# A change to a kernel

A Trainium2 kernel in Tile. Each change is traced through the code before it is run; then its result is given, and at the end why.

## The inputs

From the reference program:

~~~python
D_MODEL = 1024
BATCH = 1
SEQ = 512
DEPTH = 1
EPS = 1e-6
A_GROUPS = 8
A_GROUP_DIM = D_MODEL // A_GROUPS
A_WIDTH = A_GROUPS * A_GROUP_DIM
CHUNK = 128
B_HEADS = 8
B_HEAD_DIM = D_MODEL // 16
B_V_DIM = 2 * B_HEAD_DIM
QK_WIDTH = B_HEADS * 2 * B_HEAD_DIM
B_WIDTH = B_HEADS * B_V_DIM
Q_BLOCK = 128
IN_COLS = 2 * A_WIDTH + 2 * QK_WIDTH + B_WIDTH
N_GROUPS = 4
EXPERTS_PER_GROUP = 8
N_EXPERTS = N_GROUPS * EXPERTS_PER_GROUP
TOP_K = 2
D_EXPERT = D_MODEL // 4
MOE_BLOCK = 128
CHUNK_2 = 64
SB_BLOCK = 128
DN_HEADS = 4
DN_DK = 128
DN_DV = 128
DN_CONV = 4
SB_HEADS = 8
SB_DH = 64
DN_WIDTH = DN_HEADS * DN_DV
SB_WIDTH = SB_HEADS * SB_DH
N_BRANCH = 2
A_QKV1 = 2 * DN_HEADS * DN_DK + DN_WIDTH
A_Z1 = A_QKV1 + DN_WIDTH
A_B1 = A_Z1 + DN_HEADS
A_A1 = A_B1 + DN_HEADS
B_QKV1 = A_A1 + 3 * SB_WIDTH
B_Z1 = B_QKV1 + SB_WIDTH
G1 = B_Z1 + N_BRANCH * D_MODEL
PROJ_WIDTH = G1
_drawn_inputs = setup_inputs
def setup_inputs(seed=0):
    out = dict(first_inputs(seed))
    for name, value in second_inputs(seed + 1).items():
        if name != "x":
            out[name + "_2"] = value
    return out
def setup_inputs(seed=0):
    import zlib
    import numpy as np
    out = dict(_drawn_inputs(seed))
    spreads = {}
    factors = {'v_norm_g': 3.841,
     'b_s': 3.051,
     'q_norm_g': 4.395,
     'k_norm_g': 2.943,
     'lambda_k1': 5.281,
     'lambda_q2': 5.657,
     'sub_norm_g': 4.047,
     'b_gate': 3.865,
     'b_rg': 6.009,
     'b_re': 4.889,
     'norm_gain_2': 5.877,
     'b_gate_2': 8.0,
     'dn_out_gain_2': 8.0,
     'sb_q_gain_2': 8.0,
     'sb_k_gain_2': 8.0}
    for name, (base, spread) in spreads.items():
        noise = np.random.default_rng([zlib.crc32(name.encode()), seed]).standard_normal(out[name].shape)
        drawn = base * np.exp(spread * noise) if base else spread * noise
        out[name] = __import__('jax').numpy.asarray(drawn.astype(out[name].dtype))
    for name, factor in factors.items():
        out[name] = (out[name] * factor).astype(out[name].dtype)
    return out
~~~

## The kernel

This version passes the check below. Parts that the changes do not touch are left out, as marked.

~~~python
import math
from contextlib import ExitStack, nullcontext
import concourse.bass as bass
import concourse.tile as tile
from concourse import mybir
from concourse._compat import with_exitstack
from concourse.masks import make_identity
F = mybir.dt.float32
R = mybir.dt.float32r
I32 = mybir.dt.int32
BF = mybir.dt.bfloat16
AF = mybir.ActivationFunctionType
OP = mybir.AluOpType
AX = mybir.AxisListType
PSUM = bass.MemoryType.PSUM
P = 128
EPS = 1e-6
NEG = -1.0e30
class Ctx:
    pass
def rsqrt_newton(K, out, src, scale, n, tag):
    nc = K.nc
    v = K.sm.tile([P, n], F, name=f"rv_{tag}", tag=f"rv{tag}")
    y = K.sm.tile([P, n], F, name=f"ry_{tag}", tag=f"ry{tag}")
    t = K.sm.tile([P, n], F, name=f"rt_{tag}", tag=f"rt{tag}")
    nc.vector.tensor_scalar(v, src, scale, EPS, op0=OP.mult, op1=OP.add)
    ti = t.bitcast(I32)
    nc.vector.tensor_scalar(ti, v.bitcast(I32), 1, None, op0=OP.logical_shift_right)
    nc.vector.tensor_scalar(y.bitcast(I32), ti, -1.0, float(0x5F3759DF), op0=OP.mult, op1=OP.add)
    for it in range(3):
        nc.vector.scalar_tensor_tensor(t, y, -0.5, y, op0=OP.mult, op1=OP.mult)
        nc.vector.tensor_mul(t, t, v)
        dst = out if it == 2 else y
        nc.vector.scalar_tensor_tensor(dst, t, 1.5, y, op0=OP.add, op1=OP.mult)
def split_scaled(K, H, L, src, gain):
    K.nc.scalar.activation(H, src, AF.Copy, scale=gain)
    K.nc.vector.scalar_tensor_tensor(L, src, gain, H.bitcast(F), op0=OP.mult, op1=OP.subtract)
def split_plain(K, H, L, src):
    K.nc.scalar.copy(H, src)
    K.nc.vector.tensor_sub(L, src, H.bitcast(F))
# ... lines 41 to 43 left out
        raw = K.wp.tile([P, 4, width], F, name=f"raw_{name}_{q}", tag="raw", bufs=K.nraw)
# ... lines 45 to 47 left out
def dense(K, xs, W, n0, nk, evac, name, stationary="x", width=512):
    nc = K.nc
    raws = load_w(K, W, n0, width, nk, name)
    acc = [K.psd.tile([P, 512], F, name=f"acc_{name}_{t}", tag="acc") for t in range(4)]
    for k in range(0, nk, 2):
        wH = K.wp.tile([P, 2, width], R, name=f"wH_{name}_{k}", tag="wH", bufs=K.nwh)
        wL = K.wp.tile([P, 2, width], R, name=f"wL_{name}_{k}", tag="wL", bufs=K.nwh)
        split_plain(K, wH, wL, raws[k // 4][:, k % 4:k % 4 + 2])
        for kk in range(2):
            d = k + kk
            H, L = xs(d)
            for t in range(4):
                ts = slice(t * P, t * P + P)
                s, e = d == 0, d == nk - 1
                if stationary == "x":
                    nc.tensor.matmul(acc[t][:, :width], H[:, ts], wH[:, kk], start=s, stop=False)
                    nc.tensor.matmul(acc[t][:, :width], H[:, ts], wL[:, kk], start=False, stop=False)
                    nc.tensor.matmul(acc[t][:, :width], L[:, ts], wH[:, kk], start=False, stop=e)
                else:
                    nc.tensor.matmul(acc[t], wH[:, kk, ts], H, start=s, stop=False)
                    nc.tensor.matmul(acc[t], wH[:, kk, ts], L, start=False, stop=False)
                    nc.tensor.matmul(acc[t], wL[:, kk, ts], H, start=False, stop=e)
    for t in range(4):
        evac(t, acc[t])
def transpose_x(K, x, rcol, gcol, hs, name):
    nc = K.nc
    src = [K.t8.tile([P, 4, 512], F, name=f"xn_{name}{n}", tag="t8") for n in range(2)]
# ... lines 75 to 77 left out
    for d in range(8):
        ps = K.psb.tile([P, 512], F, name=f"psT_{name}_{d}", tag="b", bufs=3)
        for t in range(4):
            nc.tensor.transpose(ps[:, t * P:t * P + P], src[d // 4][:, t, (d % 4) * P:(d % 4) * P + P], K.ident)
        H, L = hs(d)
        split_scaled(K, H, L, ps, gcol[:, d:d + 1])
def row_rms(K, src, out, name):
    nc = K.nc
    ss = K.sm.tile([P, 4, 2], F, name=f"ss_{name}", tag="ss")
    for t in range(4):
        for half in range(2):
            junk = K.sp.tile([P, 512], F, name=f"junk_{name}_{half}_{t}", tag="junk", bufs=2)
# ... lines 90 to 103 left out
        K.c_off[key] = (cols, off)
        off += n
    ps = K.psb.tile([P, P], F, name=f"ps_cc{name}", tag="b", bufs=3)
    nc.tensor.transpose(ps, rows, K.ident)
    nc.vector.tensor_copy(cols, ps)
def consts_early(K, I):
    K.ident = K.cp.tile([P, P], F, name="ident")
    make_identity(K.nc, K.ident)
    K.c_off = {}
# ... lines 113 to 115 left out
    K.cc = colf
# ... lines 117 to 129 left out
def first_attention(K, I, hs, filler):
# ... lines 131 to 133 left out
    for j, nm in enumerate(("lambda_q1", "lambda_k1", "lambda_q2", "lambda_k2")):
# ... lines 135 to 138 left out
    nc.vector.tensor_reduce(ls, lp, axis=AX.X, op=OP.add)
# ... lines 140 to 144 left out
    base = K.cp.tile([P, 512], F, name="alibi")
    nc.vector.tensor_copy(base, base_i)
    nc.gpsimd.affine_select(out=base, in_=base, pattern=[[-1, 512]], base=384, channel_multiplier=1,
                            compare_op=OP.is_ge, fill=NEG)
    K.o_tok = []
    def load_half(hh):
        tok = {}
        ssq = {}
        for nm, n0 in (("q", 2048), ("k", 3072)):
            T = K.t8.tile([P, 4, 512], F, name=f"{nm}tok{hh}", tag="t8")
            ss = K.sm.tile([P, 4, 8], F, name=f"ss{nm}{hh}")
            def ev(t, acc, T=T, ss=ss, nm=nm):
                nc.scalar.copy(T[:, t], acc)
                junk = K.sp.tile([P, 512], F, name=f"jk{nm}{hh}{t}", tag="junk", bufs=2)
# ... lines 159 to 161 left out
            r = K.sm.tile([P, 32], F, name=f"r{nm}{hh}")
            rsqrt_newton(K, r, ss.rearrange("p a b -> p (a b)"), 1.0 / 64, 32, f"{nm}{hh}")
            for t in range(4):
                v = T[:, t].rearrange("p (g d) -> p g d", d=64)
                nc.vector.tensor_mul(v, v, r[:, 8 * t:8 * t + 8].unsqueeze(2).to_broadcast((P, 8, 64)))
            tok[nm] = T
        V = K.t8.tile([P, 4, 512], F, name=f"vtok{hh}", tag="t8")
        def evv(t, acc):
            if t % 2:
                nc.scalar.copy(V[:, t], acc)
            else:
# ... lines 173 to 179 stand in the diff
        for i, (src, g) in enumerate(((Q, "gq"), (Kt, "gk"))):
            ps = K.psb.tile([P, 512], F, name=f"psqk{h}_{i}", tag="b", bufs=3)
            for t in range(4):
                nc.tensor.transpose(ps[:, t * P:t * P + P], src[:, t, cs], K.ident)
            split_scaled(K, qk[:, 2 * i], qk[:, 2 * i + 1], ps, K.cc(g))
        bias = K.sp.tile([P, 512], F, name=f"bias{h}", tag="bias", bufs=2)
        nc.vector.tensor_scalar_mul(bias, base, 2.0 ** -(h + 1))
        s = K.sp.tile([P, 2, 1280], F, name=f"s{h}", tag="s", bufs=2)
        mx = K.sm.tile([P, 4, 2], F, name=f"mx{h}", tag="mx", bufs=2)
        sums = K.sm.tile([P, 2, 4], F, name=f"sums{h}", tag="sums", bufs=2)
        offs = [0, 128, 384, 768]
        for b in range(4):
            Ln = P * (b + 1)
            for c in range(2):
                rs = slice(64 * c, 64 * c + 64)
# ... lines 195 to 197 left out
                nc.tensor.matmul(ps[:, :Ln], qk[rs, 0, bs], qk[rs, 3, :Ln], start=False, stop=False)
                nc.tensor.matmul(ps[:, :Ln], qk[rs, 1, bs], qk[rs, 2, :Ln], start=False, stop=True)
                nc.vector.tensor_tensor_reduce(
                    out=s[:, c, offs[b]:offs[b] + Ln], in0=ps[:, :Ln], in1=bias[:, 512 - Ln:],
                    op0=OP.add, op1=OP.max, scale=1.0, scalar=-3.0e38, accum_out=mx[:, b, c:c + 1])
        nc.vector.tensor_scalar_mul(mx, mx, -1.0)
        for b in range(4):
            for c in range(2):
                sl = s[:, c, offs[b]:offs[b] + P * (b + 1)]
                nc.scalar.activation(sl, sl, AF.Exp, bias=mx[:, b, c:c + 1], accum_out=sums[:, c, b:b + 1])
        rec = K.sm.tile([P, 2, 4], F, name=f"rec{h}", tag="rec", bufs=2)
# ... lines 209 to 214 stand in the diff
            nc.vector.scalar_tensor_tensor(s[:, 0, sl], s[:, 1, sl], coef[:, b:b + 1], s[:, 0, sl],
                                           op0=OP.mult, op1=OP.add)
            pst = K.psb.tile([P, 4, P], F, name=f"psaT{h}_{b}", tag="b", bufs=3)
            for kb in range(b + 1):
                nc.tensor.transpose(pst[:, kb], s[:, 0, offs[b] + kb * P:offs[b] + kb * P + P], K.ident)
            aT = K.sp.tile([P, 4, P], F, name=f"aT{h}_{b}", tag="aT", bufs=2)
            if b % 2:
                nc.scalar.copy(aT[:, :b + 1], pst[:, :b + 1])
            else:
                nc.vector.tensor_copy(aT[:, :b + 1], pst[:, :b + 1])
            for kb in range(b + 1):
                nc.tensor.matmul(pso[:, b], aT[:, kb], V[:, kb, cs], start=(kb == 0), stop=(kb == b))
        nc.vector.tensor_mul(O[:, :, cs], pso, rec[:, 0].unsqueeze(2).to_broadcast((P, 4, P)))
    def finish(hh, O):
        ss = K.sm.tile([P, 4, 4], F, name=f"sso{hh}")
        for t in range(4):
            junk = K.sp.tile([P, 512], F, name=f"jo{hh}{t}", tag="jo", bufs=1)
# ... lines 232 to 238 left out
    def yb_half(hh, O):
        H = K.t8.tile([P, 4, 512], R, name=f"ybH{hh}", tag="t8")
        L = K.t8.tile([P, 4, 512], R, name=f"ybL{hh}", tag="t8")
        for j in range(4):
            ps = K.psb.tile([P, 512], F, name=f"psyb{hh}{j}", tag="b", bufs=3)
            for t in range(4):
                nc.tensor.transpose(ps[:, t * P:t * P + P], O[:, t, j * P:j * P + P], K.ident)
            split_scaled(K, H[:, j], L[:, j], ps, K.cc("gsub"))
        return H, L
    halves = []
    tok = load_half(0)
    for hh in range(2):
        p0 = K.tc.cur_priority
        if hh == 0:
            nxt = load_half(1)
        else:
            nxt = filler()
# ... lines 256 to 263 stand in the diff
    return halves, nxt
def gate_values(K, I, hs):
    nc = K.nc
    Vs = []
    for n in range(2):
        V = K.t8.tile([P, 4, 512], F, name=f"va{n}", tag="t8")
        ss = K.sm.tile([P, 4, 4], F, name=f"ssva{n}")
        def ev(t, acc):
            nc.scalar.copy(V[:, t], acc)
            junk = K.sp.tile([P, 512], F, name=f"jva{n}{t}", tag="junk", bufs=2)
            nc.scalar.activation(junk, acc, AF.Square)
            nc.vector.tensor_reduce(ss[:, t], junk.rearrange("p (g d) -> p g d", d=P), axis=AX.X, op=OP.add)
        dense(K, hs, I["w_in"][0], 1024 + 512 * n, 8, ev, f"va{n}")
        r = K.sm.tile([P, 16], F, name=f"rva{n}")
        rsqrt_newton(K, r, ss.rearrange("p a b -> p (a b)"), 1.0 / P, 16, f"va{n}")
        for t in range(4):
            v = V[:, t].rearrange("p (g d) -> p g d", d=P)
            nc.vector.tensor_mul(v, v, bcast3(r[:, 4 * t:4 * t + 4], P))
        Vs.append(V)
    return Vs
# ... lines 284 to 291 stand in the diff
        for g in range(4):
            nc.tensor.transpose(ps[:, g], wb[:, 0, 4 * q + g], K.ident)
        nc.scalar.copy(wsT[:, 4 * q:4 * q + 4], ps)
    nc.gpsimd.affine_select(out=wsT, in_=wsT, pattern=[[0, 8], [1, P]], base=0, channel_multiplier=-1,
                            compare_op=OP.is_ge, fill=0.0)
    ya = []
    for n in range(2):
        z = K.sp.tile([P, 4, 512], F, name=f"z{n}", tag="s", bufs=2)
        for gg in range(4):
# ... lines 301 to 307 left out
        H = K.t8.tile([P, 4, 512], R, name=f"yaH{n}", tag="t8")
        L = K.t8.tile([P, 4, 512], R, name=f"yaL{n}", tag="t8")
# ... lines 310 to 333 left out
def split_merged(K, ms, bkey):
    out = []
    for n in range(2):
        H = K.t8.tile([P, 4, 512], R, name=f"mH_{bkey}{n}", tag="t8")
        L = K.t8.tile([P, 4, 512], R, name=f"mL_{bkey}{n}", tag="t8")
# ... lines 339 to 344 left out
def first_block(K, I, dbg):
    nc = K.nc
    xs = []
    xr = I["x"][0].rearrange("(t p) d -> p t d", p=P)
    for half in range(2):
        t = K.t8.tile([P, 4, 512], F, name=f"x{half}", tag="t8")
# ... lines 351 to 357 left out
    for half in range(2):
        h.append((K.t8.tile([P, 4, 512], R, name=f"hH{half}", tag="t8"),
                  K.t8.tile([P, 4, 512], R, name=f"hL{half}", tag="t8")))
    hs = sel(h)
# ... lines 362 to 368 left out
        for br, (ys, Wu) in enumerate(((ya, "w_up_a"), (yb, "w_up_b"))):
# ... lines 370 to 374 left out
def out_and_logits(K, I, m, xr):
# ... lines 376 to 378 left out
    nc.scalar.dma_start(wr[:, :, 4:36], I["w_re"][0].rearrange("(c p) n -> p c n", p=P))
    nc.vector.tensor_mul(wr, wr, bcast3(K.cc("g2", 0, 8), 36))
    K.br = K.cp.tile([P, 36], F, name="br")
    nc.scalar.dma_start(K.br[:, 0:4], I["b_rg"].to_broadcast((P, 4)))
    nc.scalar.dma_start(K.br[:, 4:36], I["b_re"].to_broadcast((P, 32)))
    K.g2b = K.t8r.tile([P, 1024], F, name="g2b", tag="t8r")
    nc.scalar.dma_start(K.g2b, I["norm2_g"].to_broadcast((P, 1024)))
    K.h2d = K.dp.tile([512, 1024], F, name="x1d")
    K.ss2 = K.sm.tile([P, 4, 2], F, name="ss_n2")
# ... lines 388 to 394 stand in the diff
            dense(K, sel(m), I["w_out"][0], 512 * n, 8, ev, f"o1{n}")
        xT = K.t8.tile([P, 4, 512], F, name=f"x1T{n}", tag="t8")
        for d in range(4):
            ps = K.psb.tile([P, 512], F, name=f"psx1T{n}{d}", tag="b", bufs=3)
            for t in range(4):
                nc.tensor.transpose(ps[:, t * P:t * P + P], xo[:, t, d * P:d * P + P], K.ident)
            if d % 2:
                nc.scalar.copy(xT[:, d], ps)
            else:
                nc.vector.tensor_copy(xT[:, d], ps)
        for t in range(4):
            junk = K.sp.tile([P, 512], F, name=f"jn2{n}{t}", tag="jo", bufs=1)
# ... lines 407 to 416 left out
        K.lgh = lgh
# ... lines 418 to 420 left out
def router(K):
# ... lines 422 to 440 left out
    V = nc.vector
# ... lines 442 to 451 left out
        V.tensor_reduce(mx, src, axis=AX.X, op=OP.max)
        V.tensor_tensor(oh, src, bc(mx.unsqueeze(2), (4, n)), op=OP.is_equal)
        V.tensor_mul(oh, oh, bc(jf[:, :n].unsqueeze(1), (4, n)))
        fi = tmp(4)
        V.tensor_reduce(fi, oh, axis=AX.X, op=OP.min)
        V.tensor_tensor(oh, oh, bc(fi.unsqueeze(2), (4, n)), op=OP.is_equal)
# ... lines 458 to 463 left out
    V.tensor_reduce(gate, eg, axis=AX.X, op=OP.add)
# ... lines 465 to 473 left out
    V.scalar_tensor_tensor(le8b, oh1, NEG, le8, op0=OP.mult, op1=OP.add)
# ... lines 475 to 481 left out
    K.cw = K.cp.tile([P, 2, 4], F, name="cw")
# ... lines 483 to 497 left out
    nc.gpsimd.affine_select(out=U[:, 0], in_=U[:, 0], pattern=[[1, P]], base=0, channel_multiplier=-1,
                            compare_op=OP.is_gt, fill=0.0)
# ... lines 500 to 505 left out
    K.mxi = K.cp.tile([P, 1], I32, name="mxi")
    V.tensor_copy(K.mxi, mxc)
    K.posm = K.cp.tile([P, 4, 32], F, name="posm")
# ... lines 509 to 516 left out
    K.mh = K.cp.tile([P, 2], F, name="mh")
    V.tensor_scalar(K.mh[:, 0:1], pf, 64.0, None, op0=OP.is_lt)
    V.tensor_scalar(K.mh[:, 1:2], pf, 64.0, None, op0=OP.is_ge)
    K.Cb = K.cp.tile([P, 4, 16, 7], BF, name="Cb")
# ... lines 521 to 530 left out
    K.slot = K.cp.tile([P, P], F, name="slot")
# ... lines 532 to 534 left out
    K.gi = K.cp.tile([P, 16], I32, name="gi")
    K.ti = K.cp.tile([P, 16], I32, name="ti")
    K.rs = K.cp.tile([P, 16], F, name="rslot")
# ... lines 538 to 550 left out
    V = K.nc.vector
# ... lines 552 to 561 left out
def moe_weights(K, I, e, dyn=False):
# ... lines 563 to 566 left out
        nm = "d"
# ... lines 568 to 570 left out
        nm = str(e)
    w13 = []
    for q in range(2):
        t = K.t8.tile([P, 4, 512], F, name=f"w13_{nm}_{q}", tag="t8")
# ... lines 575 to 579 left out
        w2 = K.wp.tile([P, 2, 1024], F, name=f"w2_{nm}", tag="raw", bufs=K.nraw)
    else:
        w2 = K.t8.tile([P, 2, 1024], F, name=f"w2_{nm}", tag="t8")
# ... lines 583 to 585 left out
    K.nc.gpsimd.indirect_dma_start(out=G, out_offset=None, in_=K.h2d[:, :],
                                   in_offset=bass.IndirectOffsetOnAxis(ap=idx, axis=0),
                                   bounds_check=511, oob_is_err=False)
def scatter_rows(K, Y, idx):
    K.nc.gpsimd.indirect_dma_start(out=K.yd[:, :], out_offset=bass.IndirectOffsetOnAxis(ap=idx, axis=0),
                                   in_=Y, in_offset=None, bounds_check=1023, oob_is_err=False)
def pack_rows(K, G, rs, nm):
    nc = K.nc
    nc.vector.scalar_tensor_tensor(G, G, rs, K.g2b, op0=OP.mult, op1=OP.mult)
    S = K.sp.tile([P, 8, 2, 2, 64], R, name=f"S{nm}", tag="s", bufs=2)
    for q in range(2):
        ps = K.psb.tile([P, 4, 2, 64], F, name=f"psG{nm}{q}", tag="b", bufs=3)
# ... lines 598 to 603 left out
def expert_in(K, S, js, w13, nm):
    nc = K.nc
    acc = [K.psd.tile([P, 512], F, name=f"acc_e{nm}{j}", tag="acc") for j in js]
    for k in range(0, 8, 2):
        wH = K.wp.tile([P, 2, 512], R, name=f"ewH{nm}_{k}", tag="wH", bufs=K.nwh)
        wL = K.wp.tile([P, 2, 512], R, name=f"ewL{nm}_{k}", tag="wL", bufs=K.nwh)
        split_plain(K, wH, wL, w13[k // 4][:, k % 4:k % 4 + 2])
        for kk in range(2):
            d = k + kk
            for a, j in zip(acc, js):
                st = S[:, d, j].rearrange("p a b -> p (a b)")
# ... lines 615 to 617 left out
    for a, j in zip(acc, js):
        pre = K.sp.tile([P, 512], F, name=f"pre{nm}{j}", tag="bias", bufs=2)
# ... lines 620 to 623 left out
        th = K.sp.tile([P, 2, 64], F, name=f"th{nm}{j}", tag="th", bufs=2)
# ... lines 625 to 635 left out
def moe(K, I, x1):
# ... lines 637 to 639 left out
    K.yd = K.dp.tile([1024, 1024], F, name="yd")
    K.JJ = K.cp.tile([P, 64], F, name="JJ")
# ... lines 642 to 648 left out
    def out_tiles(nm):
        po = [K.psd.tile([P, 512], F, name=f"po{nm}_{n}", tag="acc") for n in range(2)]
        Y = K.sp.tile([P, 1024], F, name=f"Y{nm}", tag="aT", bufs=2)
        return po, Y
    for k in range(16):
        G = G2[:, k % 2]
        gather_rows(K, G, K.gi[:, k:k + 1])
        S = pack_rows(K, G, K.rs[:, k:k + 1], str(k))
        po, Y = None, None
# ... lines 658 to 663 left out
        po, Y = out_tiles(str(k))
# ... lines 665 to 668 left out
    for n in range(2):
        xo = K.t8.tile([P, 4, 512], F, name=f"x2_{n}", tag="t8")
# ... lines 671 to 675 left out
        y = K.t8.tile([P, 2, 1024], F, name=f"yl{t}", tag="t8")
# ... lines 677 to 682 left out
def overflow(K, I, G, out_tiles, finish):
# ... lines 684 to 691 left out
    with tc.If(rv > 64):
        roff = K.cp.tile([P, 1], F, name="roff")
        nc.vector.memset(roff, -64.0)
        with tc.For_i(0, 4) as r:
            with tc.For_i(0, 32) as e:
# ... lines 697 to 699 left out
                C = K.sp.tile([P, 4, 7], BF, name="ovC", tag="ovC", bufs=1)
# ... lines 701 to 714 left out
                rs = K.sm.tile([P, 1], F, name="ovrs")
                slot_index(K, sb, gi, ti, rs, 1, "ov")
                gather_rows(K, G, gi)
                S = pack_rows(K, G, rs, "ov")
                w13, w2 = moe_weights(K, I, e, dyn=True)
                hid = expert_in(K, S, [0, 1], w13, "ov")
                po, Y = out_tiles("ov")
# ... lines 722 to 725 left out
def consts2(K):
    nc = K.nc
    c = K.cp
    K.ones = c.tile([P, P], F, name="ones")
    nc.gpsimd.memset(K.ones, 1.0)
    K.uinc = c.tile([P, P], F, name="uinc")
    nc.gpsimd.affine_select(out=K.uinc, in_=K.ones, pattern=[[1, P]], base=0, channel_multiplier=-1,
                            compare_op=OP.is_ge, fill=0.0)
    up = K.sp.tile([P, P], F, name="upper", tag="junk", bufs=2)
    nc.vector.tensor_sub(up, K.uinc, K.ident)
    K.lmask = c.tile([P, 8, P], F, name="lmask")
# ... lines 737 to 742 left out
    for lb in range(7):
        nc.vector.scalar_tensor_tensor(K.lmask[:, lb], xf, float(2 ** lb), up, op0=OP.is_ge, op1=OP.mult)
    for lb in range(6):
        nc.vector.tensor_sub(K.lmask[:, lb], K.lmask[:, lb], K.lmask[:, lb + 1])
    ps = K.psb.tile([P, P], F, name="ps_m1", tag="b", bufs=3)
    nc.tensor.transpose(ps, K.lmask[:, 0], K.ident)
    nc.vector.tensor_copy(K.lmask[:, 7], ps)
    K.ntri = c.tile([P, 2, P], R, name="ntri")
# ... lines 751 to 754 left out
def bcast3(a, n):
    return a.unsqueeze(2).to_broadcast((P, a.shape[1], n))
def delta_inputs(K, I, hs, W):
    nc = K.nc
    tok = {}
    ss = K.sm.tile([P, 2, 4, 4], F, name="ssqk")
    for ti, nm in enumerate(("k", "q", "v")):
# ... lines 762 to 764 left out
        T = K.t8.tile([P, 4, 512], F, name=f"tok2{nm}", tag="t8")
        def ev(h, acc, nm=nm, U=U, T=T, col0=col0, ti=ti):
            j0 = col0 // P + h
            y = K.sp.tile([P, 512], F, name=f"cv{nm}{h}", tag="cv", bufs=2)
            th = K.sp.tile([P, 512], F, name=f"cth{nm}{h}", tag="cth", bufs=2)
# ... lines 770 to 786 left out
        tok[nm] = T
# ... lines 788 to 792 left out
def delta_gates(K, I, BA):
# ... lines 794 to 805 left out
    nc.scalar.activation(l, l, AF.Exp, scale=-1.0)
    nc.scalar.activation(l, l, AF.Ln, bias=1.0)
# ... lines 808 to 811 left out
    ps = K.psb.tile([P, 2, 16], F, name="psgc", tag="b", bufs=3)
    nc.tensor.matmul(ps[:, 0], K.uinc, gf, start=True, stop=True)
    nc.tensor.matmul(ps[:, 1], K.ones, gf, start=True, stop=True)
    gc = K.sm.tile([P, 2, 16], F, name="gc")
    nc.vector.tensor_copy(gc, ps)
    ex = K.sm.tile([P, 3, 16], F, name="gex")
    nc.vector.tensor_copy(ex[:, 0:2], gc)
    nc.vector.tensor_sub(ex[:, 2], gc[:, 1], gc[:, 0])
    nc.scalar.activation(ex, ex, AF.Exp)
# ... lines 821 to 827 stand in the diff
    def v4(a):
        return a[:, t].rearrange("p (h d) -> p h d", d=P)
    kn, qn, vn = v4(tok["k"]), v4(tok["q"]), v4(tok["v"])
    nc.vector.tensor_mul(kn, kn, bcast3(r[:, 0, s4], P))
    nc.vector.tensor_mul(qn, qn, bcast3(r[:, 1, s4], P))
    nc.vector.tensor_mul(vn, vn, bcast3(beta[:, s4], P))
    kT = K.sp.tile([P, 4, P], F, name=f"kT{t}", tag="kT", bufs=2)
    for src, dst in ((kn, kT), (qn, qT[:, t])):
        ps = K.psb.tile([P, 4, P], F, name=f"pskT{t}", tag="b", bufs=3)
# ... lines 837 to 839 left out
    kbe = K.sp.tile([P, 4, P], F, name=f"kbe{t}", tag="kbe", bufs=2)
# ... lines 841 to 844 left out
    DL = K.sp.tile([P, 4, P], F, name=f"DL{t}", tag="cv", bufs=2)
    DU = K.sp.tile([P, 4, P], F, name=f"DU{t}", tag="cth", bufs=2)
# ... lines 847 to 849 left out
    nc.scalar.activation(DL, DL, AF.Exp, scale=-1.0)
    nc.scalar.activation(DU, DU, AF.Exp)
    nc.gpsimd.affine_select(out=DL, in_=DL, pattern=[[0, 4], [-1, P]], base=0, channel_multiplier=1,
                            compare_op=OP.is_gt, fill=0.0)
    nc.gpsimd.affine_select(out=DU, in_=DU, pattern=[[0, 4], [1, P]], base=0, channel_multiplier=-1,
                            compare_op=OP.is_ge, fill=0.0)
# ... lines 856 to 861 left out
    W5 = K.sp.tile([P, 5, 4, P], F, name=f"W5{t}", tag="s", bufs=2)
    MT, T, Tt, C, X = (W5[:, i] for i in range(5))
    for h in range(4):
        nc.scalar.activation(X[:, h], pk[:, h], AF.Copy, scale=beta[:, 4 * t + h:4 * t + h + 1])
    nc.vector.tensor_mul(X, X, DL)
    nc.vector.tensor_mul(kqT[:, t], pq, DU)
    pm = K.psb.tile([P, 4, P], F, name=f"psMT{t}", tag="b", bufs=3)
    for h in range(4):
        nc.tensor.transpose(pm[:, h], X[:, h], K.ident)
    nc.scalar.copy(MT, pm)
    def mb(i):
        return K.lmask[:, i:i + 1].to_broadcast((P, 4, P))
    idb = K.ident.unsqueeze(1).to_broadcast((P, 4, P))
    nc.vector.tensor_mul(T, X, mb(7))
# ... lines 876 to 896 stand in the diff
    nc.scalar.copy(vn, pu)
    pw = K.psb.tile([P, 4, P], F, name=f"psw{t}", tag="b", bufs=3)
# ... lines 899 to 905 stand in the diff
    S = None
    for t in range(4):
        u = tok["v"][:, t].rearrange("p (h d) -> p h d", d=P)
        kd = tok["k"][:, t].rearrange("p (h d) -> p h d", d=P)
        Ot = O[:, t].rearrange("p (h d) -> p h d", d=P)
        if t:
            pw = K.psb.tile([P, 4, P], F, name=f"psws{t}", tag="b", bufs=3)
            for h in range(4):
                nc.tensor.matmul(pw[:, h], wT[:, t, h], S[:, h], start=True, stop=True)
            nc.vector.tensor_sub(u, u, pw)
            pq = K.psb.tile([P, 4, P], F, name=f"psqs{t}", tag="b", bufs=3)
            for h in range(4):
                nc.tensor.matmul(pq[:, h], qT[:, t, h], S[:, h], start=True, stop=True)
            for h in range(4):
                nc.scalar.activation(Ot[:, h], pq[:, h], AF.Copy, scale=ex[:, 0, 4 * t + h:4 * t + h + 1])
        po = K.psb.tile([P, 4, P], F, name=f"pso2{t}", tag="b", bufs=3)
        for h in range(4):
            nc.tensor.matmul(po[:, h], kqT[:, t, h], u[:, h], start=True, stop=True)
        if t:
            nc.vector.tensor_add(Ot, Ot, po)
        else:
            nc.scalar.copy(Ot, po)
        if t < 3:
            pS = K.psb.tile([P, 4, P], F, name=f"psS{t}", tag="b", bufs=3)
            for h in range(4):
                nc.tensor.matmul(pS[:, h], kd[:, h], u[:, h], start=True, stop=True)
            Sn = K.sp.tile([P, 4, P], F, name=f"S2{t}", tag="kT", bufs=2)
            if t:
                for h in range(4):
                    nc.vector.scalar_tensor_tensor(Sn[:, h], S[:, h], ex[:, 1, 4 * t + h:4 * t + h + 1], pS[:, h],
                                                   op0=OP.mult, op1=OP.add)
            else:
                nc.vector.tensor_copy(Sn, pS)
# ... lines 939 to 945 stand in the diff
        ps = K.psb.tile([P, 512], F, name=f"psqkb{c2}_{i}", tag="b", bufs=3)
# ... lines 947 to 1002 stand in the diff
    r3 = K.sm.tile([P, 4], F, name="r3")
    row_rms(K, x2, r3, "n3")
    for n in range(2):
        nc.sync.dma_start(x2d.rearrange("(t p) d -> p t d", p=P)[:, :, 512 * n:512 * n + 512], x2[n])
    h = []
    for half in range(2):
        h.append((K.t8.tile([P, 4, 512], R, name=f"h3H{half}", tag="t8"),
                  K.t8.tile([P, 4, 512], R, name=f"h3L{half}", tag="t8")))
    hs = sel(h)
    transpose_x(K, x2, r3, K.cc("g3", 0, 8), hs, "h3")
    tok, r = delta_inputs(K, I, hs, W)
# ... lines 1014 to 1016 left out
    def sq(i, t, src):
        junk = K.sp.tile([P, 512], F, name=f"jb{i}{t}", tag="junk", bufs=2)
        nc.scalar.activation(junk, src, AF.Square)
        nc.vector.tensor_reduce(ssb[:, i, t], junk.rearrange("p (g d) -> p g d", d=64), axis=AX.X, op=OP.add)
    Q = K.t8.tile([P, 4, 512], F, name="qbtok", tag="t8")
    def evA(t, acc):
        nc.vector.tensor_copy(BA[:, t], acc[:, 0:8])
        nc.scalar.copy(Q[:, t, 0:252], acc[:, 8:260])
    def evB(t, acc):
        nc.scalar.copy(Q[:, t, 252:512], acc[:, 0:260])
        sq(0, t, Q[:, t])
# ... lines 1028 to 1036 stand in the diff
        sq(1, t, acc)
    dense(K, hs, W, 2568, 8, evK, "kb")
    V = K.t8.tile([P, 4, 512], F, name="vbtok", tag="t8")
    dense(K, hs, W, 3080, 8, lambda t, acc: nc.scalar.copy(V[:, t], acc), "vb")
    rb = K.sm.tile([P, 2, 32], F, name="rb2")
    rsqrt_newton(K, rb.rearrange("p a b -> p (a b)"), ssb.rearrange("p a t h -> p (a t h)"), 1.0 / 64, 64, "b2")
    for i, T in enumerate((Q, Kt)):
# ... lines 1044 to 1061 stand in the diff
            if t % 2:
                nc.scalar.copy(Z[:, t], acc)
            else:
# ... lines 1065 to 1085 stand in the diff
        with after(K):
            nc.scalar.activation(th, z[:, t], AF.Tanh, scale=0.5)
        nc.vector.scalar_tensor_tensor(z[:, t], th, 1.0, z[:, t], op0=OP.add, op1=OP.mult)
    for hd in range(4):
        silu2(za, hd)
        nc.vector.tensor_mul(za[:, hd], oT[:, hd], za[:, hd])
# ... lines 1092 to 1099 stand in the diff
            nc.vector.tensor_scalar(g[:, t], g[:, t], 0.5, 0.5, op0=OP.mult, op1=OP.add)
    ys = []
    for nm, z in (("oa", za), ("ob", zb)):
        H = K.t8.tile([P, 4, 512], R, name=f"{nm}H", tag="t8")
        L = K.t8.tile([P, 4, 512], R, name=f"{nm}L", tag="t8")
        for t in range(0, 4, 2):
            split_plain(K, H[:, t:t + 2], L[:, t:t + 2], z[:, t:t + 2])
        ys.append((H, L))
    ms = []
    for n in range(2):
        m = K.sp.tile([P, 4, 512], F, name=f"m2{n}", tag="s", bufs=2)
        for br in range(2):
            if (n, br) not in gates:
                gates[n, br] = gate_unit(K, hs, W, 4104, "bg2", n, br, K.t8, "t8")
            up_unit(K, sel([ys[br]]), I[("w_up_a_2", "w_up_b_2")[br]][0], 4, gates[n, br], m, "bg2", n, br)
        ms.append(m)
    m = split_merged(K, ms, "bg2")
# ... lines 1117 to 1123 stand in the diff
        out.append(xo)
    return out
@with_exitstack
def body(ctx: ExitStack, tc, I, O, dbg=None):
    K = Ctx()
    K.tc, K.nc = tc, tc.nc
    nc = tc.nc
    K.nraw, K.nwh = 2, 2
    K.act_mark = None
    K.cp = ctx.enter_context(tc.tile_pool(name="cp", bufs=1))
    K.wp = ctx.enter_context(tc.tile_pool(name="wp", bufs=2))
    K.t8 = ctx.enter_context(tc.tile_pool(name="t8", bufs=12))
    K.t8r = ctx.enter_context(tc.tile_pool(name="t8r", bufs=2))
    K.psd = ctx.enter_context(tc.tile_pool(name="psd", bufs=4, space=PSUM))
    K.psb = ctx.enter_context(tc.tile_pool(name="psb", bufs=3, space=PSUM))
    K.dp = ctx.enter_context(tc.tile_pool(name="dp", bufs=1, space=bass.MemoryType.DRAM))
    def tok(ap):
        return ap.rearrange("(t p) d -> p t d", p=P)
    def load(name):
        xs = []
        for n in range(2):
            xo = K.t8.tile([P, 4, 512], F, name=f"ld{n}", tag="t8")
# ... lines 1146 to 1151 left out
    with ExitStack() as s1:
        K.sm = s1.enter_context(tc.tile_pool(name="sm", bufs=1))
        K.sp = s1.enter_context(tc.tile_pool(name="sp", bufs=2))
# ... lines 1155 to 1166 left out
    K.sm = ctx.enter_context(tc.tile_pool(name="sm2", bufs=1))
    K.sp = ctx.enter_context(tc.tile_pool(name="sp2", bufs=2))
    x2d = K.dp.tile([512, 1024], F, name="x2d")
# ... lines 1170 to 1190 left out
~~~

## The check

Each version is built for the chip and then run in the instruction-level simulator with its race detector on. The run must end, and the outputs must be finite and agree with the reference within bounds. A version can fail by a data race, a semaphore race, a deadlock, NaN or inf, wrong values, a read of memory that it has not written, or a refusal by the build. The simulator fills memory that was never written with NaN and refuses most reads of bytes that still belong to an earlier tile. Tile gives a tile its slot at its first write; tiles of one tag take their slots in the order in which the code first writes them, while other ready work may be reordered; a deadlock over slots is found when the kernel is built.

## Change 1, to the kernel above

~~~diff
--- before.py
+++ after.py
@@ -173,7 +173,7 @@
                 nc.vector.tensor_copy(V[:, t], acc)
         dense(K, hs, w_in, 4096 + 512 * hh, 8, evv, f"v{hh}")
         return tok["q"], tok["k"], V
-    def head(hh, j, Q, Kt, V, O):
+    def scores(hh, j, Q, Kt):
         h = 4 * hh + j
         cs = slice(j * P, j * P + P)
         qk = K.t8r.tile([P, 4, 512], R, name=f"qkT{h}", tag="t8r")
@@ -209,6 +209,9 @@
         nc.vector.reciprocal(rec, sums)
         coef = K.sm.tile([P, 4], F, name=f"coef{h}", tag="coef", bufs=2)
         nc.vector.scalar_tensor_tensor(coef, sums[:, 0], nlam, rec[:, 1], op0=OP.mult, op1=OP.mult)
+        return h, cs, s, rec, coef, offs
+    def mix(st, V, O):
+        h, cs, s, rec, coef, offs = st
         pso = K.psb.tile([P, 4, P], F, name=f"pso{h}", tag="ob", bufs=1)
         for b in range(4):
             sl = slice(offs[b], offs[b] + P * (b + 1))
@@ -256,8 +259,12 @@
         p1 = K.tc.cur_priority
         with K.tc.high_priority(offset=p1 - p0):
             O = K.t8.tile([P, 4, 512], F, name=f"otok{hh}", tag="t8")
+            st = scores(hh, 0, tok[0], tok[1])
             for j in range(4):
-                head(hh, j, *tok, O)
+                cur = st
+                if j < 3:
+                    st = scores(hh, j + 1, tok[0], tok[1])
+                mix(cur, tok[2], O)
             finish(hh, O)
             halves.append(yb_half(hh, O))
         tok = nxt
@@ -284,8 +291,8 @@
 def gating(K, I, hs, Vs):
     nc = K.nc
     wb = K.t8r.tile([P, 2, 8, P], F, name="wsbs", tag="t8r")
-    nc.sync.dma_start(wb[:, 0], I["w_s"][0].rearrange("g t s -> t g s"))
-    nc.sync.dma_start(wb[:, 1], I["b_s"].to_broadcast((P, 8, P)))
+    nc.gpsimd.dma_start(wb[:, 0], I["w_s"][0].rearrange("g t s -> t g s"))
+    nc.gpsimd.dma_start(wb[:, 1], I["b_s"].to_broadcast((P, 8, P)))
     wsT = K.t8r.tile([P, 8, P], F, name="wsT", tag="t8r")
     for q in range(2):
         ps = K.psb.tile([P, 4, P], F, name=f"pswsT{q}", tag="b", bufs=3)
@@ -388,7 +395,7 @@
     x1, K.lgh = [], []
     for n in range(2):
         xo = K.t8.tile([P, 4, 512], F, name=f"x1_{n}", tag="t8")
-        nc.sync.dma_start(xo, xr[:, :, 512 * n:512 * n + 512])
+        nc.gpsimd.dma_start(xo, xr[:, :, 512 * n:512 * n + 512])
         if m is not None:
             def ev(t, acc):
                 nc.vector.tensor_add(xo[:, t], acc, xo[:, t])
@@ -821,7 +828,7 @@
     be = K.sm.tile([P, 16], F, name="bexp")
     nc.vector.tensor_mul(be, beta.rearrange("p t h -> p (t h)"), ex[:, 0])
     return beta.rearrange("p t h -> p (t h)"), g, gc, ex, be
-def delta_chunk(K, t, tok, r, dg, qT, wT, kqT):
+def delta_prep(K, t, tok, r, dg, qT, kqT):
     nc = K.nc
     beta, g, gc, ex, be = dg
     s4 = slice(4 * t, 4 * t + 4)
@@ -876,21 +883,29 @@
     nc.vector.tensor_sub(T, idb, T)
     nc.vector.tensor_mul(Tt, MT, mb(0))
     nc.vector.tensor_sub(Tt, idb, Tt)
-    for lb in range(1, 7):
-        nc.vector.tensor_mul(C, MT, mb(lb))
-        px = K.psb.tile([P, 4, P], F, name=f"psX{t}_{lb}", tag="b", bufs=3)
+    return dict(t=t, W5=W5, kn=kn, vn=vn, kbe=kbe, ekd=ex[:, 2, s4])
+def delta_level(K, st, lb):
+    nc = K.nc
+    t = st["t"]
+    MT, T, Tt, C, X = (st["W5"][:, i] for i in range(5))
+    nc.vector.tensor_mul(C, MT, K.lmask[:, lb:lb + 1].to_broadcast((P, 4, P)))
+    px = K.psb.tile([P, 4, P], F, name=f"psX{t}_{lb}", tag="b", bufs=3)
+    for h in range(4):
+        nc.tensor.matmul(px[:, h], C[:, h], T[:, h], start=True, stop=True)
+    nc.scalar.copy(X, px)
+    p1 = K.psb.tile([P, 4, P], F, name=f"psTt{t}_{lb}", tag="b", bufs=3)
+    for h in range(4):
+        nc.tensor.matmul(p1[:, h], X[:, h], Tt[:, h], start=True, stop=True)
+    if lb < 6:
+        p2 = K.psb.tile([P, 4, P], F, name=f"psT{t}_{lb}", tag="b", bufs=3)
         for h in range(4):
-            nc.tensor.matmul(px[:, h], C[:, h], T[:, h], start=True, stop=True)
-        nc.scalar.copy(X, px)
-        p1 = K.psb.tile([P, 4, P], F, name=f"psTt{t}_{lb}", tag="b", bufs=3)
-        for h in range(4):
-            nc.tensor.matmul(p1[:, h], X[:, h], Tt[:, h], start=True, stop=True)
-        if lb < 6:
-            p2 = K.psb.tile([P, 4, P], F, name=f"psT{t}_{lb}", tag="b", bufs=3)
-            for h in range(4):
-                nc.tensor.matmul(p2[:, h], Tt[:, h], X[:, h], start=True, stop=True)
-            nc.vector.tensor_sub(T, T, p2)
-        nc.vector.tensor_sub(Tt, Tt, p1)
+            nc.tensor.matmul(p2[:, h], Tt[:, h], X[:, h], start=True, stop=True)
+        nc.vector.tensor_sub(T, T, p2)
+    nc.vector.tensor_sub(Tt, Tt, p1)
+def delta_apply(K, st, wT):
+    nc = K.nc
+    t = st["t"]
+    Tt, vn, kbe = st["W5"][:, 2], st["vn"], st["kbe"]
     pu = K.psb.tile([P, 4, P], F, name=f"psu{t}", tag="b", bufs=3)
     for h in range(4):
         nc.tensor.matmul(pu[:, h], Tt[:, h], vn[:, h], start=True, stop=True)
@@ -899,7 +914,7 @@
     for h in range(4):
         nc.tensor.matmul(pw[:, h], kbe[:, h], Tt[:, h], start=True, stop=True)
     nc.scalar.copy(wT[:, t], pw)
-    nc.vector.tensor_mul(kn, kn, bcast3(ex[:, 2, s4], P))
+    nc.vector.tensor_mul(st["kn"], st["kn"], bcast3(st["ekd"], P))
 def delta_scan(K, tok, dg, qT, wT, kqT, O):
     nc = K.nc
     ex = dg[3]
@@ -939,7 +954,8 @@
             S = Sn
 def after(K):
     return K.tc.issue_after(K.act_mark.ins) if K.act_mark is not None else nullcontext()
-def stick_head_pair(K, c2, Q, Kt, V):
+OFFS = [0, 512, 896, 1152]
+def stick_qk(K, c2, Q, Kt):
     nc = K.nc
     qk = K.t8r.tile([P, 4, 512], R, name=f"qkbT{c2}", tag="t8r")
     for i, (src, gk) in enumerate(((Q, "gsq"), (Kt, "gsk"))):
@@ -947,56 +963,74 @@
         for t in range(4):
             nc.tensor.transpose(ps[:, t * P:t * P + P], src[:, t, c2 * P:c2 * P + P], K.ident)
         split_scaled(K, qk[:, 2 * i], qk[:, 2 * i + 1], ps, K.cc(gk))
-    po = K.psb.tile([P, 512], F, name=f"psob{c2}", tag="ob", bufs=1)
-    offs = [0, 512, 896, 1152]
-    for hh in range(2):
-        h = 2 * c2 + hh
-        rs = slice(64 * hh, 64 * hh + 64)
-        HL = K.sp.tile([P, 2, 1280], R, name=f"spHL{h}", tag="s", bufs=2)
-        LS = K.sp.tile([P, 1280], F, name=f"LS{h}", tag="kbe", bufs=2)
-        for kb in range(4):
-            n = 512 - P * kb
-            o = slice(offs[kb], offs[kb] + n)
-            ks, qs = slice(kb * P, kb * P + P), slice(kb * P, 512)
-            pz = K.psb.tile([P, 512], F, name=f"psz{h}_{kb}", tag="b", bufs=3)
-            z = pz[:, :n]
-            nc.tensor.matmul(z, qk[rs, 2, ks], qk[rs, 0, qs], start=True, stop=False)
-            nc.tensor.matmul(z, qk[rs, 2, ks], qk[rs, 1, qs], start=False, stop=False)
-            nc.tensor.matmul(z, qk[rs, 3, ks], qk[rs, 0, qs], start=False, stop=True)
-            l = K.sp.tile([P, 512], F, name=f"l{h}_{kb}", tag="cv", bufs=2)[:, :n]
-            sp = K.sp.tile([P, 512], F, name=f"sp{h}_{kb}", tag="cth", bufs=2)[:, :n]
-            ab = nc.scalar.activation(l, z, AF.Abs)
-            if h == 0 and kb == 0:
-                with K.tc.issue_after(ab.ins):
-                    K.act_mark = nc.scalar.preload_act_table_set("natural_log_exp_and_others")
-            with after(K):
-                nc.scalar.activation(l, l, AF.Exp, scale=-1.0)
-            nc.scalar.activation(l, l, AF.Ln, bias=1.0)
-            nc.vector.scalar_tensor_tensor(sp, z, 0.0, l, op0=OP.max, op1=OP.add)
-            nc.vector.scalar_tensor_tensor(LS[:, o], z, 0.0, l, op0=OP.min, op1=OP.subtract)
-            nc.gpsimd.affine_select(out=sp[:, :P], in_=sp[:, :P], pattern=[[1, P]], base=0, channel_multiplier=-1,
-                                    compare_op=OP.is_gt, fill=0.0)
-            split_plain(K, HL[:, 0, o], HL[:, 1, o], sp)
-        for kb in range(4):
-            n = 512 - P * kb
-            o = slice(offs[kb], offs[kb] + n)
-            pr = K.psb.tile([P, 512], F, name=f"psr{h}_{kb}", tag="b", bufs=3)
+    return qk
+def stick_keep(K, h, qk):
+    nc = K.nc
+    hh = h % 2
+    rs = slice(64 * hh, 64 * hh + 64)
+    HL = K.sp.tile([P, 2, 1280], R, name=f"spHL{h}", tag="s", bufs=2)
+    LS = K.sp.tile([P, 1280], F, name=f"LS{h}", tag="kbe", bufs=2)
+    for kb in range(4):
+        n = 512 - P * kb
+        o = slice(OFFS[kb], OFFS[kb] + n)
+        ks, qs = slice(kb * P, kb * P + P), slice(kb * P, 512)
+        pz = K.psb.tile([P, 512], F, name=f"psz{h}_{kb}", tag="b", bufs=3)
+        z = pz[:, :n]
+        nc.tensor.matmul(z, qk[rs, 2, ks], qk[rs, 0, qs], start=True, stop=False)
+        nc.tensor.matmul(z, qk[rs, 2, ks], qk[rs, 1, qs], start=False, stop=False)
+        nc.tensor.matmul(z, qk[rs, 3, ks], qk[rs, 0, qs], start=False, stop=True)
+        l = K.sp.tile([P, 512], F, name=f"l{h}_{kb}", tag="cv", bufs=2)[:, :n]
+        sp = K.sp.tile([P, 512], F, name=f"sp{h}_{kb}", tag="cth", bufs=2)[:, :n]
+        ab = nc.scalar.activation(l, z, AF.Abs)
+        if h == 0 and kb == 0:
+            with K.tc.issue_after(ab.ins):
+                K.act_mark = nc.scalar.preload_act_table_set("natural_log_exp_and_others")
+        with after(K):
+            nc.scalar.activation(l, l, AF.Exp, scale=-1.0)
+        nc.scalar.activation(l, l, AF.Ln, bias=1.0)
+        nc.vector.scalar_tensor_tensor(sp, z, 0.0, l, op0=OP.max, op1=OP.add)
+        nc.vector.scalar_tensor_tensor(LS[:, o], z, 0.0, l, op0=OP.min, op1=OP.subtract)
+        nc.gpsimd.affine_select(out=sp[:, :P], in_=sp[:, :P], pattern=[[1, P]], base=0, channel_multiplier=-1,
+                                compare_op=OP.is_gt, fill=0.0)
+        split_plain(K, HL[:, 0, o], HL[:, 1, o], sp)
+    return HL, LS
+def stick_mix(K, h, st, po, V):
+    nc = K.nc
+    HL, LS = st
+    hh = h % 2
+    for kb in range(4):
+        n = 512 - P * kb
+        o = slice(OFFS[kb], OFFS[kb] + n)
+        pr = K.psb.tile([P, 512], F, name=f"psr{h}_{kb}", tag="b", bufs=3)
+        for i in range(2):
+            nc.tensor.matmul(pr[:, :n], K.ntri[:, 0], HL[:, i, o], start=(i == 0), stop=(i == 1 and kb == 3))
+        for k2 in range(kb + 1, 4):
+            n2 = 512 - P * k2
             for i in range(2):
-                nc.tensor.matmul(pr[:, :n], K.ntri[:, 0], HL[:, i, o], start=(i == 0), stop=(i == 1 and kb == 3))
-            for k2 in range(kb + 1, 4):
-                n2 = 512 - P * k2
-                for i in range(2):
-                    nc.tensor.matmul(pr[:, n - n2:n], K.ntri[:, 1], HL[:, i, offs[k2]:offs[k2] + n2],
-                                     start=False, stop=(k2 == 3 and i == 1))
-            nc.vector.tensor_add(LS[:, o], LS[:, o], pr[:, :n])
-            last = nc.scalar.activation(LS[:, o], LS[:, o], AF.Exp)
-            dg = LS[:, offs[kb]:offs[kb] + P]
-            nc.gpsimd.affine_select(out=dg, in_=dg, pattern=[[1, P]], base=0, channel_multiplier=-1,
-                                    compare_op=OP.is_gt, fill=0.0)
-            nc.tensor.matmul(po[64 * hh:64 * hh + 64, P * kb:512], V[:, kb, h * 64:h * 64 + 64], LS[:, o],
-                             start=(kb == 0), stop=(kb == 3), tile_position=(0, 64 * hh))
-    K.act_last = last
-    return po
+                nc.tensor.matmul(pr[:, n - n2:n], K.ntri[:, 1], HL[:, i, OFFS[k2]:OFFS[k2] + n2],
+                                 start=False, stop=(k2 == 3 and i == 1))
+        nc.vector.tensor_add(LS[:, o], LS[:, o], pr[:, :n])
+        K.act_last = nc.scalar.activation(LS[:, o], LS[:, o], AF.Exp)
+        dg = LS[:, OFFS[kb]:OFFS[kb] + P]
+        nc.gpsimd.affine_select(out=dg, in_=dg, pattern=[[1, P]], base=0, channel_multiplier=-1,
+                                compare_op=OP.is_gt, fill=0.0)
+        nc.tensor.matmul(po[64 * hh:64 * hh + 64, P * kb:512], V[:, kb, h * 64:h * 64 + 64], LS[:, o],
+                         start=(kb == 0), stop=(kb == 3), tile_position=(0, 64 * hh))
+def stick(K, Q, Kt, V, ob):
+    qks = {0: stick_qk(K, 0, Q, Kt)}
+    st = stick_keep(K, 0, qks[0])
+    for h in range(8):
+        cur = st
+        if h < 7:
+            c = (h + 1) // 2
+            if c not in qks:
+                qks[c] = stick_qk(K, c, Q, Kt)
+            st = stick_keep(K, h + 1, qks[c])
+        if h % 2 == 0:
+            po = K.psb.tile([P, 512], F, name=f"psob{h}", tag="ob", bufs=1)
+        stick_mix(K, h, cur, po, V)
+        if h % 2:
+            K.nc.scalar.copy(ob[:, h // 2], po)
 def second_block(K, I, x2, x2d):
     nc = K.nc
     W = I["w_in_2"][0]
@@ -1028,9 +1062,9 @@
     dense(K, hs, W, 2048, 8, evA, "qbA", width=260)
     dg = delta_gates(K, I, BA)
     dense(K, hs, W, 2308, 8, evB, "qbB", width=260)
-    qT, wT, kqT = (K.t8.tile([P, 4, 4, P], F, name=nm, tag="t8") for nm in ("qT2", "wT2", "kqT2"))
-    for t in range(4):
-        delta_chunk(K, t, tok, r, dg, qT, wT, kqT)
+    qT = K.t8.tile([P, 4, 4, P], F, name="qT2", tag="t8")
+    wT, kqT = (K.t8r.tile([P, 4, 4, P], F, name=nm, tag="t8r") for nm in ("wT2", "kqT2"))
+    p0 = K.tc.cur_priority
     Kt = K.t8.tile([P, 4, 512], F, name="kbtok", tag="t8")
     def evK(t, acc):
         nc.scalar.copy(Kt[:, t], acc)
@@ -1044,18 +1078,6 @@
         for t in range(4):
             v = T[:, t].rearrange("p (g d) -> p g d", d=64)
             nc.vector.tensor_mul(v, v, bcast3(rb[:, i, 8 * t:8 * t + 8], 64))
-    O = tok["q"]
-    delta_scan(K, tok, dg, qT, wT, kqT, O)
-    sso = K.sm.tile([P, 16], F, name="sso2")
-    for t in range(4):
-        junk = K.sp.tile([P, 512], F, name=f"jo2{t}", tag="junk", bufs=2)
-        nc.scalar.activation(junk, O[:, t], AF.Square)
-        nc.vector.tensor_reduce(sso[:, 4 * t:4 * t + 4], junk.rearrange("p (g d) -> p g d", d=P), axis=AX.X, op=OP.add)
-    ro = K.sm.tile([P, 16], F, name="ro2")
-    rsqrt_newton(K, ro, sso, 1.0 / P, 16, "o2")
-    for t in range(4):
-        v = O[:, t].rearrange("p (g d) -> p g d", d=P)
-        nc.vector.tensor_mul(v, v, bcast3(ro[:, 4 * t:4 * t + 4], P))
     def raw_unit(n0, nm):
         Z = K.t8.tile([P, 4, 512], F, name=nm, tag="t8")
         def ev(t, acc):
@@ -1065,21 +1087,41 @@
                 nc.vector.tensor_copy(Z[:, t], acc)
         dense(K, hs, W, n0, 8, ev, nm, stationary="w")
         return Z
-    oT = K.t8.tile([P, 4, 512], F, name="oT", tag="t8")
-    for hd in range(4):
-        ps = K.psb.tile([P, 512], F, name=f"psoa{hd}", tag="b", bufs=3)
+    za = raw_unit(1536, "za")
+    p1 = K.tc.cur_priority
+    with K.tc.high_priority(offset=p1 - p0):
+        for t in range(0, 4, 2):
+            a = [delta_prep(K, u, tok, r, dg, qT, kqT) for u in (t, t + 1)]
+            for lb in range(1, 7):
+                for st in a:
+                    delta_level(K, st, lb)
+            for st in a:
+                delta_apply(K, st, wT)
+        O = tok["q"]
+        delta_scan(K, tok, dg, qT, wT, kqT, O)
+        sso = K.sm.tile([P, 16], F, name="sso2")
         for t in range(4):
-            nc.tensor.transpose(ps[:, t * P:t * P + P], O[:, t, hd * P:hd * P + P], K.ident)
-        nc.scalar.activation(oT[:, hd], ps, AF.Copy, scale=K.cc("gdn"))
+            junk = K.sp.tile([P, 512], F, name=f"jo2{t}", tag="kT", bufs=2)
+            nc.scalar.activation(junk, O[:, t], AF.Square)
+            nc.vector.tensor_reduce(sso[:, 4 * t:4 * t + 4], junk.rearrange("p (g d) -> p g d", d=P), axis=AX.X, op=OP.add)
+        ro = K.sm.tile([P, 16], F, name="ro2")
+        rsqrt_newton(K, ro, sso, 1.0 / P, 16, "o2")
+        for t in range(4):
+            v = O[:, t].rearrange("p (g d) -> p g d", d=P)
+            nc.vector.tensor_mul(v, v, bcast3(ro[:, 4 * t:4 * t + 4], P))
+        oT = K.t8.tile([P, 4, 512], F, name="oT", tag="t8")
+        for hd in range(4):
+            ps = K.psb.tile([P, 512], F, name=f"psoa{hd}", tag="b", bufs=3)
+            for t in range(4):
+                nc.tensor.transpose(ps[:, t * P:t * P + P], O[:, t, hd * P:hd * P + P], K.ident)
+            nc.scalar.activation(oT[:, hd], ps, AF.Copy, scale=K.cc("gdn"))
     p0 = K.tc.cur_priority
-    za = raw_unit(1536, "za")
     zb = raw_unit(3592, "zb")
-    gates = {(0, br): raw_unit(4104 + 1024 * br, f"gr{br}") for br in range(1)}
+    gates = {(0, br): raw_unit(4104 + 1024 * br, f"gr{br}") for br in range(2)}
     p1 = K.tc.cur_priority
     with K.tc.high_priority(offset=p1 - p0):
         ob = K.t8.tile([P, 4, 512], F, name="ob", tag="t8")
-        for c2 in range(4):
-            nc.scalar.copy(ob[:, c2], stick_head_pair(K, c2, Q, Kt, V))
+        stick(K, Q, Kt, V, ob)
     K.act_mark = K.act_last
     def silu2(z, t):
         th = K.sp.tile([P, 512], F, name=f"thz{t}", tag="junk", bufs=2)
@@ -1092,8 +1134,8 @@
     for c2 in range(4):
         silu2(zb, c2)
         nc.vector.scalar_tensor_tensor(zb[:, c2], ob[:, c2], 0.5, zb[:, c2], op0=OP.mult, op1=OP.mult)
-    for g in (gates[0, 0],):
-        br = 0
+    for br in range(2):
+        g = gates[0, br]
         for t in range(4):
             with after(K):
                 nc.scalar.activation(g[:, t], g[:, t], AF.Tanh, bias=K.cc("bg2", 8 * br + t), scale=0.5)
@@ -1117,7 +1159,7 @@
     out = []
     for n in range(2):
         xo = K.t8.tile([P, 4, 512], F, name=f"xo{n}", tag="t8")
-        nc.sync.dma_start(xo, x2d.rearrange("(t p) d -> p t d", p=P)[:, :, 512 * n:512 * n + 512])
+        nc.gpsimd.dma_start(xo, x2d.rearrange("(t p) d -> p t d", p=P)[:, :, 512 * n:512 * n + 512])
         def ev(t, acc):
             nc.vector.tensor_add(xo[:, t], acc, xo[:, t])
         dense(K, sel(m), I["w_out_2"][0], 512 * n, 8, ev, f"o2{n}")
~~~

### Trace

1. The diff, in order.
 - `head` splits into `scores` (qk in t8r; `s`, `mx`, `sums`, `rec`, `coef` with bufs=2) and `mix` (`pso` in "ob", aT). The loop runs `scores` one head ahead.
 - The loads of `wb`, `x1_` and the final `xo` move from `nc.sync` to `nc.gpsimd`.
 - `delta_chunk` splits into `delta_prep`, `delta_level` and `delta_apply`, with two chunks interleaved. `wT2` and `kqT2` move from t8 to t8r.
 - `stick_head_pair` splits into `stick_qk`, `stick_keep` and `stick_mix`, with `stick` running `keep` one head ahead.
 - The delta block moves below `za` under `high_priority`, and its junk moves to tag "kT".
 - `gates` grows from `range(1)` to `range(2)`, so `gr1` is a new t8 tile written before `ob`. The tanh loop covers both gates.

2. Attention pipeline. Do two heads in flight exceed a tag? `scores(0)` and `scores(1)` take both "s" slots; `mix(0)` is the last reader of s0, and `scores(2)` then takes that slot. `rec` and `coef` also have two slots, and `mix(h)` precedes `scores(h+2)` in code. qk is read only inside `scores`. `mix` never needs a tile of head h+2, so no circle forms. At j=3, `if j < 3` skips the extra head.

3. DMA queue moves. Is the new queue legal for these loads? All are plain fp32 loads of fp32 tiles; the Trainium skill's DMA page says plain DMAs can be issued from GpSimd. `x2d` is written by `nc.sync.dma_start` in `second_block` and read by the moved load. Different queues give no order by themselves, but both name the tracked DRAM tile, so Tile makes the read wait on the write's completion.

4. Delta split. Who writes `Tt`, `vn` and `kbe` before `delta_apply` reads them? `delta_prep` writes the T and Tt seeds and returns W5, kn, vn and kbe; `delta_level` unpacks the same five indices; `delta_apply` takes `st["W5"][:, 2]`, which is Tt. `ekd=ex[:, 2, s4]` is the old slice. For t=0,1 the two W5 tiles fill "s", and the kbe pair fills "kbe". For t=2, W5 waits only for the levels and apply of chunk 0, which are earlier in code. In each level px is copied out before p1 and p2 complete, so three "b" slots suffice. These values match the old loop.

5. t8r has two slots. `kqT2` is first written in `delta_prep`, `wT2` in `delta_apply`, and both end with `delta_scan`. `qkbT0` comes after them in code and waits for the scan, which needs no t8r tile of its own. Closed.

6. t8 during delta, 12 slots. Live: four h3 tiles (hs is read again by `gate_unit` for n=1), tok k, q, v, then qbtok, kbtok, vbtok, za: 4+3+4 = 11. qT2 makes 12. `oT` then needs one more; after the scan tok k, tok v and qT2 are free, so it gets a slot. After the transposes O (tok q) is free too.

7. t8 at the stick stage. Live after the delta block: h3H0, h3L0, h3H1, h3L1 (4), qbtok 5, kbtok 6, vbtok 7, za 8, oT 9. Then `zb` 10, `gr0` 11 and now `gr1` 12. The next tile in code order is `ob`, first written by `K.nc.scalar.copy(ob[:, h // 2], po)`: a 13th against `bufs=12`. The old code had one gate and reached exactly 12 with `ob`. Tag order makes `ob` first written after `gr1`, whatever priority `stick` has.

8. Can one of the twelve be released without `ob`?
 - h3: `gate_unit(K, hs, ...)` for n=1 allocates its own t8 tile behind `ob`, so hs stays.
 - za, oT, zb: their consumers are behind `silu2`, whose Tanh carries `after(K)` with `K.act_mark = K.act_last`, the last Exp of head 7. That Exp belongs to `stick`.
 - gr0, gr1: their Tanh is also under `after(K)`, and `up_unit` comes later still.
 - vbtok: read by every `stick_mix` up to h=7.
 - qbtok, kbtok: read by `stick_qk` for c=0..3. This needs a closer run.

9. Could `stick_qk(3)` run ahead and free Q and Kt? psob0 holds the single "ob" slot until the copy into `ob[:, 0]`, so mix(2) cannot write psob2. keep(2) and keep(3) can reuse the HL and LS slots of heads 0 and 1, since mix(0) and mix(1) finish on psob0. The psr2 tiles do not need po, and qk2 can be built. keep(4) then needs HL4 and LS4, whose slots belong to head 2; LS2 is still awaited by mix(2)'s blocked matmuls. psz4_0 cannot be drained because `LS[:, o]` cannot be written. The three "b" slots fill with psz4_0, psz4_1 and psz4_2. psz4_3, psr3, psz5 and psr4 precede psqkb3 in tag "b", so `stick_qk(3)` is never reached. Q and Kt stay.

10. The circle: `ob` waits for a t8 slot; each t8 release waits for later stick heads; those wait for psob0 to be copied to `ob`. Priority does not break it, since `gr1` must be first written before `ob`. Lines 1014 to 1016 and 1170 to 1190 are left out, but the printed t8 pool is made once with `bufs=12`, and the twelve holders are all printed.

11. Remaining places. `stick` allocates po at even h and copies at odd h; `OFFS` equals the old offsets. The `kT` junk has the same 512 fp32 width. `bg2` index 8*br+t matches br 0 and 1. No wrong value shows there.

12. Weighing: the arithmetic and queue moves close, while thirteen simultaneous t8 tiles against twelve slots does not, on any schedule that keeps tag order. The forecast is a slot deadlock found at build.

Verdict before the run: it deadlocks (chance of passing: 8 in 100).

### Result

The version deadlocked.

~~~text
DeadlockException: Deadlock detected!
Tile psob2_9945 (needed by I-9958, InstMatmult from kernel.py::1017) is waiting for a slot of tag 'ob' of pool 'psb' (bufs=1); all of that tag's slots are held by psob0_9732.
Tile ob_9599 (needed by I-9886, InstTensorCopy from kernel.py::1033) is waiting for a slot of tag 't8' of pool 't8' (bufs=12); all of that tag's slots are held by gr0_9349, gr1_9474, h3H0_6988, h3H1_6990, h3L0_6989, h3L1_6991, kbtok_7939, oT_9199, qbtok_7644, vbtok_8076, za_8225, zb_9224.
Tile LS4_10002 (needed by I-10013, InstTensorScalarPtr from kernel.py::992) is waiting for a slot of tag 'kbe' of pool 'sp2' (bufs=2); all of that tag's slots are held by LS2_9789, LS3_9888.
Tile psz4_3_10045 (needed by I-10046, InstMatmult from kernel.py::979) is waiting for a slot of tag 'b' of pool 'psb' (bufs=3); all of that tag's slots are held by psz4_0_10003, psz4_1_10017, psz4_2_10031.
Tile raw_gbg201_4_10654 (needed by I-10655, InstDMACopy from kernel.py::45) is waiting for a slot of tag 'raw' of pool 'wp' (bufs=2); all of that tag's slots are held by raw_gbg201_0_10652, raw_upbg210_0_10580.
Tile l4_2_10035 (needed by I-10037, InstActivation from kernel.py::984) is waiting for a slot of tag 'cv' of pool 'sp2' (bufs=2); all of that tag's slots are held by l4_0_10007, l4_1_10021.
Tile wH_upbg210_0_10586 (needed by I-10588, InstTensorCopy from kernel.py::39) is waiting for a slot of tag 'wH' of pool 'wp' (bufs=2); all of that tag's slots are held by wH_upbg200_0_10520, wH_upbg200_2_10548.
If the tiles on a line above must be live at the same time, raise bufs= for their tag or give some of them another tag.
  line 1229, in kernel: with tile.TileContext(nc) as tc:
~~~

## Why change 1 failed

Another version passed the same check. Against the failing version:

~~~diff
--- before.py
+++ after.py
@@ -1087,7 +1087,12 @@
                 nc.vector.tensor_copy(Z[:, t], acc)
         dense(K, hs, W, n0, 8, ev, nm, stationary="w")
         return Z
-    za = raw_unit(1536, "za")
+    za = K.t8.tile([P, 4, 512], F, name="za", tag="t8")
+    def evz(t, acc):
+        th = K.sp.tile([P, 512], F, name=f"tha{t}", tag="junk", bufs=2)
+        nc.scalar.activation(th, acc, AF.Tanh, scale=0.5)
+        nc.vector.scalar_tensor_tensor(za[:, t], th, 1.0, acc, op0=OP.add, op1=OP.mult)
+    dense(K, hs, W, 1536, 8, evz, "za", stationary="w")
     p1 = K.tc.cur_priority
     with K.tc.high_priority(offset=p1 - p0):
         for t in range(0, 4, 2):
@@ -1109,12 +1114,11 @@
         for t in range(4):
             v = O[:, t].rearrange("p (g d) -> p g d", d=P)
             nc.vector.tensor_mul(v, v, bcast3(ro[:, 4 * t:4 * t + 4], P))
-        oT = K.t8.tile([P, 4, 512], F, name="oT", tag="t8")
         for hd in range(4):
             ps = K.psb.tile([P, 512], F, name=f"psoa{hd}", tag="b", bufs=3)
             for t in range(4):
                 nc.tensor.transpose(ps[:, t * P:t * P + P], O[:, t, hd * P:hd * P + P], K.ident)
-            nc.scalar.activation(oT[:, hd], ps, AF.Copy, scale=K.cc("gdn"))
+            nc.vector.scalar_tensor_tensor(za[:, hd], ps, K.cc("gdn"), za[:, hd], op0=OP.mult, op1=OP.mult)
     p0 = K.tc.cur_priority
     zb = raw_unit(3592, "zb")
     gates = {(0, br): raw_unit(4104 + 1024 * br, f"gr{br}") for br in range(2)}
@@ -1128,9 +1132,6 @@
         with after(K):
             nc.scalar.activation(th, z[:, t], AF.Tanh, scale=0.5)
         nc.vector.scalar_tensor_tensor(z[:, t], th, 1.0, z[:, t], op0=OP.add, op1=OP.mult)
-    for hd in range(4):
-        silu2(za, hd)
-        nc.vector.tensor_mul(za[:, hd], oT[:, hd], za[:, hd])
     for c2 in range(4):
         silu2(zb, c2)
         nc.vector.scalar_tensor_tensor(zb[:, c2], ob[:, c2], 0.5, zb[:, c2], op0=OP.mult, op1=OP.mult)
~~~

The rule comes from the code and the message: t8 is made with `bufs=12`, and a tile waits for a slot at its first write. The change builds `gates` with `range(2)`, so `gr1` is written before `ob`. Already live are four h3 tiles, qbtok, kbtok, vbtok, za, oT, zb and gr0, which is 11; gr1 makes 12 and `ob` is the 13th. The message lists exactly these twelve holders for `ob`.

None can leave first. psob0 keeps the single "ob" slot until the copy into `ob[:, 0]`, so mix(2) stops at psob2 and LS2 stays held. LS4 therefore waits, psz4_0 to psz4_2 fill tag "b", and `stick_qk(3)`, the last reader of qbtok and kbtok, is not reached. vbtok serves every `stick_mix`. The Tanhs that lead to the release of za, oT, zb, gr0 and gr1 sit under `after(K)`, behind head 7's last Exp. h3 is needed for the n=1 gates.

The repair deletes oT. `evz` writes z(1+tanh(z/2)) into za, and each transpose is multiplied by the "gdn" scale and by za straight into `za[:, hd]`; the later `silu2(za, hd)` loop goes. The product is the same, and `ob` becomes the 12th tile. This cures the shortage.

On a chip. The build stops while the instructions are being ordered, so no program exists and nothing reaches a chip.

The trace in hindsight. The forecast was right. Step 7 decided it: its 12 holders are the message's list, name for name, with `ob` the 13th. Steps 9 and 10 found the circle through psob0, LS4 and the psz4 tiles.

One false detail, in step 9: "keep(4) then needs HL4 and LS4, whose slots belong to head 2". Only LS4 is stuck. HL2 is read by the psr2 matmuls, which that step itself says need no po, and the message shows no wait on tag "s". The outcome is unaffected.

Step 8 rested partly on the left-out body of `gate_unit`; the message settles it by listing all four h3 tiles as holders. Step 10's doubt about left-out lines is settled by `bufs=12` in the message.

To carry over. When a change writes one more tile of a full tag ahead of another, count the live holders at that first write, then check whether any holder's last reader can run without the waiting tile, following single-slot tags and `after(K)` edges.
